# A change to a kernel

A Trainium2 kernel in Tile. Each change is traced through the code before it is run; then its result is given, and at the end why.

## The inputs

From the reference program:

~~~python
D_MODEL = 1024
BATCH = 1
SEQ = 512
DEPTH = 2
RET_HEAD_DIM = 128
RET_WIDTH = D_MODEL // 2
RET_HEADS = RET_WIDTH // RET_HEAD_DIM
HGRN_HEAD_DIM = 128
HGRN_WIDTH = D_MODEL - RET_WIDTH
HGRN_HEADS = HGRN_WIDTH // HGRN_HEAD_DIM
MIX_WIDTH = RET_WIDTH + HGRN_WIDTH
IN_WIDTHS = [RET_WIDTH] * 4 + [HGRN_WIDTH] * 5
IN_COLS = sum(IN_WIDTHS)
RET_CHUNK = 128
HGRN_CHUNK = 64
ROPE_BASE = 10000.0
N_EXPERTS = 16
CAPACITY_FACTOR = 2
EXPERT_FF = 1024
NORM_EPS = 1e-6
kernel_name = "hymba_style_retention_hgrn2_expert_choice_encoder"
_drawn_inputs = setup_inputs
def setup_inputs(seed: int = 0) -> dict:
    key = jax.random.key(seed)
    ks = jax.random.split(key, 14)
    f32 = jnp.float32
    x = jax.random.normal(ks[0], (BATCH, SEQ, D_MODEL), f32)
    norm1_g = 1.0 + 0.02 * jax.random.normal(ks[1], (DEPTH, D_MODEL), f32)
    w_in = jax.random.normal(ks[2], (DEPTH, D_MODEL, IN_COLS), f32) * D_MODEL ** -0.5
    ret_norm_g = 1.0 + 0.02 * jax.random.normal(ks[3], (DEPTH, RET_WIDTH), f32)
    hgrn_norm_g = 1.0 + 0.02 * jax.random.normal(ks[4], (DEPTH, HGRN_WIDTH), f32)
    w_out = jax.random.normal(ks[5], (DEPTH, MIX_WIDTH, D_MODEL), f32) * MIX_WIDTH ** -0.5
    lower_bounds = 0.1 * jax.random.normal(ks[6], (DEPTH, HGRN_WIDTH), f32)
    norm2_g = 1.0 + 0.02 * jax.random.normal(ks[7], (DEPTH, D_MODEL), f32)
    w_router = jax.random.normal(ks[8], (DEPTH, D_MODEL, N_EXPERTS), f32) * D_MODEL ** -0.5
    w_gate = jax.random.normal(ks[9], (DEPTH, N_EXPERTS, D_MODEL, EXPERT_FF), f32) * D_MODEL ** -0.5
    w_up = jax.random.normal(ks[10], (DEPTH, N_EXPERTS, D_MODEL, EXPERT_FF), f32) * D_MODEL ** -0.5
    w_down = jax.random.normal(ks[11], (DEPTH, N_EXPERTS, EXPERT_FF, D_MODEL), f32) * EXPERT_FF ** -0.5
    final_norm_g = 1.0 + 0.02 * jax.random.normal(ks[12], (D_MODEL,), f32)
    return {"x": x, "norm1_g": norm1_g, "w_in": w_in, "ret_norm_g": ret_norm_g,
            "hgrn_norm_g": hgrn_norm_g, "w_out": w_out, "lower_bounds": lower_bounds,
            "norm2_g": norm2_g, "w_router": w_router, "w_gate": w_gate, "w_up": w_up,
            "w_down": w_down, "final_norm_g": final_norm_g}
def setup_inputs(seed=0):
    import zlib
    import numpy as np
    out = dict(_drawn_inputs(seed))
    spreads = {}
    factors = {'ret_norm_g': 8.966,
     'hgrn_norm_g': 8.664,
     'lower_bounds': 7.022,
     'final_norm_g': 8.324,
     'norm2_g': 4.857}
    for name, (base, spread) in spreads.items():
        noise = np.random.default_rng([zlib.crc32(name.encode()), seed]).standard_normal(out[name].shape)
        drawn = base * np.exp(spread * noise) if base else spread * noise
        out[name] = __import__('jax').numpy.asarray(drawn.astype(out[name].dtype))
    for name, factor in factors.items():
        out[name] = (out[name] * factor).astype(out[name].dtype)
    return out
~~~

## The kernel

This version passes the check below. Parts that the changes do not touch are left out, as marked.

~~~python
from collections import deque
from contextlib import ExitStack
import numpy as np
import concourse.bass as bass
import concourse.tile as tile
from concourse import mybir
F32 = mybir.dt.float32
F32R = mybir.dt.float32r
BF = mybir.dt.bfloat16
U8 = mybir.dt.uint8
AF = mybir.ActivationFunctionType
OP = mybir.AluOpType
P = 128
S = 512
D = 1024
NT = S // P
ND = D // P
NH = 4
DEPTH = 2
NE = 16
CAP = 64
EPS = 1e-6
LEVELS = (1, 2, 4, 8, 16, 32, 64)
N_SLOTS = 21
PIECES = ((0, 512), (512, 256), (768, 256))
# ... lines 26 to 39 left out
    scale = P ** -0.5
# ... lines 41 to 55 left out
class Kernel:
    def __init__(self, ctx, tc, a, out, depth=DEPTH, dump=None):
        self.tc, self.nc, self.a, self.out = tc, tc.nc, a, out
        self.depth, self.dump = depth, dump or {}
        pool = lambda name, bufs, **k: ctx.enter_context(tc.tile_pool(name=name, bufs=bufs, **k))
# ... lines 61 to 73 left out
    def slot(self, shape, dt=F32):
        if not self.free:
            raise MemoryError(f"no slot: {[t.name for _, t in self.owner.values()]} {list(self.loaded)}")
        i = self.free.popleft()
        self.n += 1
        t = self.sp.tile([P] + list(shape), dt, tag=f"s{i}", name=f"s{i}_{self.n}")
        self.owner[id(t)] = (i, t)
        return t
    def put(self, *tiles):
        for t in tiles:
            i, _ = self.owner.pop(id(t))
            self.free.append(i)
    def tmp2(self, dt=F32, shape=(512,)):
        self.n += 1
        return self.t2.tile([P] + list(shape), dt, tag="t2", name=f"t2_{self.n}")
    def tmp4(self, shape=(1024,), dt=F32):
        self.n += 1
        return self.t4.tile([P] + list(shape), dt, tag="t4", name=f"t4_{self.n}")
    def small(self, shape, dt=F32, tag=None, bufs=None):
        self.n += 1
        tag = tag or "sm" + "x".join(map(str, shape))
        return self.sm.tile([P] + list(shape), dt, tag=tag, name=f"sm_{self.n}", bufs=bufs)
    def pj(self):
        self.n += 1
        return self.ps.tile([P, 512], F32, tag="pj", name=f"pj_{self.n}", bufs=4)
    def pb(self):
        self.n += 1
        return self.ps.tile([P, 512], F32, tag="pb", name=f"pb_{self.n}", bufs=4)
    def plan(self):
        a = self.a
        for l in range(self.depth):
            for g in self.GROUPS:
                for j in range(2):
                    self.wq.append((("in", l, g, j), a["w_in"][l, j * 512:(j + 1) * 512, g * 512:(g + 1) * 512]
# ... lines 108 to 112 left out
            for q in range(NE // 2):
# ... lines 114 to 118 left out
                if q < NE // 2 - 1:
                    for j in range(4):
                        for e in (2 * q, 2 * q + 1):
                            self.wq.append((("w_down", l, e, j), a["w_down"][l, e, j * 256:(j + 1) * 256, :]
                                            .rearrange("(k p) c -> p k c", p=P), [2, 1024]))
                else:
                    for i, (lo, n) in enumerate(PIECES):
                        m = 1024 // n
                        for j in range(ND // m):
                            self.wq.append((("w_down", l, i, j),
                                            [a["w_down"][l, e, j * m * P:(j + 1) * m * P, lo:lo + n]
                                             .rearrange("(k p) c -> p k c", p=P) for e in (2 * q, 2 * q + 1)],
                                            [2, m, n]))
    def pump(self, reserve=0, until=None, ahead=99, kinds=None):
        while self.wq and (kinds is None or self.wq[0][0][0] in kinds or until is not None) and ((len(self.free) > reserve and len(self.loaded) < ahead
                              and self.early() < self.EARLY) or until is not None):
            key, src, shape = self.wq.popleft()
            t = self.slot(shape)
            for i, part in enumerate(src if isinstance(src, list) else [src]):
                self.nc.sync.dma_start(t[:, i] if isinstance(src, list) else t, part)
            self.loaded[key] = t
            if key == until:
                return
    def early(self):
        return sum(1 for k in self.loaded if k[1] > self.layer)
    def take(self, key):
        if key not in self.loaded:
            self.pump(until=key)
        return self.loaded.pop(key)
    def consts(self):
        nc, a, cp = self.nc, self.a, self.cp
        self.rows = self.tmp2(shape=(P,))[:16]
        nc.sync.dma_start(self.rows, a["norm1_g"].rearrange("l (h p) -> (l h) p", p=P))
        self.ident = cp.tile([P, P], F32, name="ident")
        nc.sync.dma_start(self.ident, a["ident"])
        self.eps = cp.tile([P, 1], F32, name="eps")
        nc.vector.memset(self.eps, EPS)
        self.root()
        self.pick = cp.tile([P, 2, 32], F32, name="pick")
# ... lines 158 to 160 left out
    def norm_gain(self):
        nc = self.nc
        pt = self.pb()
        nc.tensor.transpose(pt[:, :16], self.rows, self.ident[:16, :16])
        self.cols1 = self.cp.tile([P, 16], F32, name="cols1")
        nc.vector.tensor_copy(self.cols1, pt[:, :16])
    def more_consts(self):
        nc, a, cp = self.nc, self.a, self.cp
        q = nc.gpsimd
        rows = self.tmp2(shape=(P,))[:40]
        r = 0
        for nm in ("ret_norm_g", "hgrn_norm_g", "lower_bounds", "norm2_g"):
            n = 16 if nm == "norm2_g" else 8
            q.dma_start(rows[r:r + n], a[nm].rearrange("l (h p) -> (l h) p", p=P))
            r += n
        pt = self.pb()
        nc.tensor.transpose(pt[:, :40], rows, self.ident[:40, :40])
        self.cols = cp.tile([P, 40], F32, name="cols")
        nc.vector.tensor_copy(self.cols, pt[:, :40])
        self.lmask = cp.tile([P, len(LEVELS), P], U8, name="lmask")
        lm = self.tmp4([len(LEVELS), P])
        q.dma_start(lm, a["lmask"])
        nc.gpsimd.tensor_copy(self.lmask, lm)
        for nm, shape in (("slots", [CAP]), ("slotcol", [1]), ("fold", [NE]), ("dec_k", [NH, 2])):
            t = cp.tile([P] + shape, F32, name=nm)
            setattr(self, nm, t)
            q.dma_start(t, a[nm])
        u = self.tmp2(shape=(P,))
        q.dma_start(u, a["upto"])
        self.upto, self.all = cp.tile([P, P], BF, name="upto"), cp.tile([P, P], BF, name="all")
        nc.gpsimd.tensor_copy(self.upto, u)
        nc.gpsimd.memset(self.all, 1.0)
        self.lower_bound()
    def lower_bound(self):
        nc, cp = self.nc, self.cp
        lb = cp.tile([P, 8, 4], F32, name="lbwork")
        l0, l1 = self.cols[:, 16:20], self.cols[:, 20:24]
        v = nc.vector
        v.tensor_tensor(lb[:, 0], l0, l1, op=OP.max)
        v.tensor_tensor(lb[:, 1], l0, lb[:, 0], op=OP.subtract)
        v.tensor_tensor(lb[:, 2], l1, lb[:, 0], op=OP.subtract)
        nc.scalar.activation(lb[:, 1:3], lb[:, 1:3], AF.Exp)
        v.tensor_tensor(lb[:, 3], lb[:, 1], lb[:, 2], op=OP.add)
# ... lines 204 to 206 left out
        v.tensor_tensor(lb[:, 5], lb[:, 1], lb[:, 2], op=OP.add)
        v.tensor_tensor(lb[:, 6], lb[:, 5], lb[:, 1], op=OP.subtract)
        v.tensor_scalar(lb[:, 7], lb[:, 6], -1.0, 1.0, op0=OP.mult, op1=OP.add)
        self.lb, self.omlb = lb[:, 6], lb[:, 7]
    def view(self, t, off, dims):
        return bass.AP(tensor=t.tensor, offset=t.offset + off, ap=[list(t.ap[0])] + [list(d) for d in dims])
    def squares(self, tt, part, lo, n, engine):
        nc = self.nc
        hv, s = self.h[tt // 2][:, tt % 2, lo:lo + n], self.ss[:, part, tt:tt + 1]
        junk = self.tmp2(BF)[:, :n]
        if engine is nc.scalar:
            nc.scalar.activation(junk, hv, AF.Square, accum_out=s)
        else:
            nc.vector.scalar_tensor_tensor(junk, hv, 1.0, hv, op0=OP.mult, op1=OP.mult, accum_out=s)
    def new_squares(self):
        self.ss = self.small([3, NT], tag="ss", bufs=2)
    def root(self):
        self.nc.scalar.activation(self.small([1], tag="root", bufs=1), self.eps, AF.Sqrt)
    def rstd(self, a, b, out=None):
        nc, v = self.nc, self.nc.vector
        w = self.small([4, NT], tag="rstd")[:, :, a:b]
        out = w[:, 3] if out is None else out
        v.scalar_tensor_tensor(w[:, 0], self.ss[:, 0, a:b], D * EPS, self.ss[:, 1, a:b], op0=OP.add, op1=OP.add)
        nc.scalar.activation(w[:, 1], w[:, 0], AF.Sqrt, scale=1.0 / D)
        v.reciprocal(w[:, 1], w[:, 1])
        v.tensor_tensor(w[:, 2], w[:, 1], w[:, 1], op=OP.mult)
        v.scalar_tensor_tensor(w[:, 2], w[:, 2], -0.5 / D, w[:, 0], op0=OP.mult, op1=OP.mult)
        v.scalar_tensor_tensor(out, w[:, 2], 1.5, w[:, 1], op0=OP.add, op1=OP.mult)
        return out
    def load_h(self, src):
        self.h = [self.slot([2, D]) for _ in range(2)]
        for tt in range(NT):
            self.nc.sync.dma_start(self.h[tt // 2][:, tt % 2], src[:, tt])
    def begin(self, l):
        self.mix_layer, self.nsplit, self.parts, self.wo = l, 0, {}, {}
        self.mH, self.mL = [None] * 2, [None] * 2
        self.xg = [self.slot([4, S]) for _ in range(2)]
    def turn_in(self, ks, banks):
        for tt in range(NT):
            for k, pt in zip(ks, banks):
                self.nc.tensor.transpose(pt[:, tt * P:(tt + 1) * P], self.h[tt // 2][:, tt % 2, k * P:(k + 1) * P],
                                         self.ident)
    def gain_in(self, ks, banks, engines):
        nc = self.nc
        for k, pt, e in zip(ks, banks, engines):
            x, g = self.xg[k // 4][:, k % 4], self.cols1[:, 8 * self.mix_layer + k:8 * self.mix_layer + k + 1]
            if e is nc.scalar:
                e.activation(x, pt, AF.Copy, scale=g)
            else:
                e.tensor_scalar(x, pt, g, None, op0=OP.mult)
    def norm1(self, l):
        nc, v = self.nc, self.nc.vector
        if l == 0:
            self.begin(0)
            self.new_squares()
            for tt in range(NT):
                self.squares(tt, 0, 0, 512, nc.scalar)
                self.squares(tt, 1, 512, 512, v)
            self.norm_gain()
            banks = [self.pb() for _ in range(4)] + [self.pj() for _ in range(4)]
            self.turn_in(range(ND), banks)
        r = self.rstd(0, NT)
        if l == 0:
            self.gain_in((0, 1, 2, 4, 3, 5, 6, 7), [banks[k] for k in (0, 1, 2, 4, 3, 5, 6, 7)],
                         (nc.scalar, v, nc.scalar, v, nc.scalar, v, nc.scalar, v))
        else:
            for tt in range(NT):
                nc.sync.dma_start(self.hd[:, tt], self.h[tt // 2][:, tt % 2])
        self.put(*self.h)
        pr = self.pb()
        for tt in range(NT):
            nc.tensor.matmul(pr[:, tt * P:(tt + 1) * P], lhsT=r[:, tt:tt + 1].to_broadcast([P, P]), rhs=self.ident,
                             start=True, stop=True)
        self.xH = [self.slot([4, S], F32R) for _ in range(2)]
        self.xL = [self.slot([4, S], F32R) for _ in range(2)]
        for k in range(ND):
            H, L = self.xH[k // 4][:, k % 4], self.xL[k // 4][:, k % 4]
            x = self.xg[k // 4][:, k % 4]
            v.tensor_tensor(x, x, pr, op=OP.mult)
            nc.scalar.activation(H, x, AF.Copy)
            (nc.gpsimd if k % 2 else v).tensor_tensor(L, x, H, op=OP.subtract)
            if k in (1, 3):
                self.split(k // 2)
        self.put(*self.xg)
    WAIT, RATE = 4, 0.7
    EARLY = 5
    BUDGET = (1.0, 1.0, 1.0, 1.0, 2.2, 1.2)
    GROUPS = (4, 5, 6, 7, 0, 1, 2, 3, 8)
    def split(self, upto):
        nc = self.nc
        while self.nsplit <= min(upto, 4 * len(self.GROUPS) - 1):
            i = self.nsplit
            self.nsplit += 1
            g, j, jj = self.GROUPS[i // 4], i % 4 // 2, i % 2
            if jj == 0:
                self.raw = self.take(("in", self.mix_layer, g, j))
            part = self.slot([2, 2, 512], F32R)
            wh, low = part[:, 0], part[:, 1]
            src = self.raw[:, 2 * jj:2 * jj + 2]
            nc.scalar.activation(wh, src, AF.Copy)
            e = nc.gpsimd if self.GROUPS[i // 4] in (7, 2) and i % 2 else nc.vector
            e.tensor_tensor(low, src, wh, op=OP.subtract)
            self.parts[i] = part
            if jj:
                self.put(self.raw)
    def proj(self, n, natural, evacuate):
        nc = self.nc
        pg = [self.pj() for _ in range(4)]
        for q in range(4):
            self.split(4 * n + q + 1)
            part = self.parts.pop(4 * n + q)
            wh, low = part[:, 0], part[:, 1]
            for c in range(4):
                cs = slice(c * P, (c + 1) * P)
                for k2 in range(2):
                    k = 2 * q + k2
                    H, L = wh[:, k2], low[:, k2]
                    xh, xl = self.xH[k // 4][:, k % 4], self.xL[k // 4][:, k % 4]
                    if natural:
                        ops = ((xh[:, cs], H), (xh[:, cs], L), (xl[:, cs], H))
                    else:
                        ops = ((H[:, cs], xh), (H[:, cs], xl), (L[:, cs], xh))
                    for i, (lhsT, rhs) in enumerate(ops):
                        nc.tensor.matmul(pg[c], lhsT=lhsT, rhs=rhs, start=(k == 0 and i == 0),
                                         stop=(k == ND - 1 and i == 2))
                if q == 3:
                    evacuate(c, pg[c])
                if c == 3:
                    self.put(part)
                yield
    def forget(self, l, d, c, ps):
        nc = self.nc
        F, K = self.F[c // 2][:, c % 2, d], self.K[c // 2][:, c % 2, d]
        nc.scalar.activation(F, ps, AF.Sigmoid)
        nc.scalar.activation(K, ps, AF.Sigmoid, scale=-1.0)
        if l > 0:
            lb, om = self.lb[:, c:c + 1], self.omlb[:, c:c + 1]
            nc.vector.tensor_scalar(F, F, om, lb, op0=OP.mult, op1=OP.add)
            nc.vector.tensor_scalar(K, K, om, None, op0=OP.mult)
    def silu_q(self, c, ps):
        nc = self.nc
        if c == 0:
            self.q = self.slot([NH, S])
        sg = self.tmp2()
        nc.scalar.activation(sg, ps, AF.Sigmoid)
        nc.vector.scalar_tensor_tensor(self.q[:, c], ps, P ** -0.5, sg, op0=OP.mult, op1=OP.mult)
    def copy_out(self, name, c, ps):
        if c == 0:
            setattr(self, name, self.slot([NT, 512]))
        self.nc.scalar.activation(getattr(self, name)[:, c], ps, AF.Copy)
    def gate_out(self, name, row, c, ps):
        nc = self.nc
        if c == 0:
            setattr(self, name, self.slot([NH, S]))
        sg = self.tmp2()
        nc.scalar.activation(sg, ps, AF.Sigmoid)
        nc.vector.scalar_tensor_tensor(getattr(self, name)[:, c], ps, self.cols[:, row + c:row + c + 1], sg,
                                       op0=OP.mult, op1=OP.mult)
    def rotate(self, name, c, ps):
        nc = self.nc
        if c == 0:
            setattr(self, name, self.slot([NH, S]))
        dst = getattr(self, name)[:, c]
        sw = self.tmp2()
        nc.scalar.activation(sw[0:64], ps[64:128], AF.Copy)
        nc.scalar.activation(sw[64:128], ps[0:64], AF.Copy)
        nc.vector.tensor_tensor(dst, ps, self.rope[:, 0], op=OP.mult)
        nc.gpsimd.tensor_tensor(sw, sw, self.rope[:, 1], op=OP.mult)
        nc.vector.tensor_tensor(dst, dst, sw, op=OP.add)
    def level_keys(self, kt, k0, m):
        kv = kt.rearrange("p (j two i) -> p j two i", two=2, i=m)
        for e in range(2):
            src = k0[:, 1 - e].rearrange("p (j two i) -> p j two i", two=2, i=m)[:, :, e]
            self.nc.scalar.activation(kv[:, :, e], src, AF.Copy)
        return kt
    def hgrn_pair(self, hp):
        nc, v = self.nc, self.nc.vector
        heads = (2 * hp, 2 * hp + 1)
        F, K = self.F[hp], self.K[hp]
        Q = self.slot([2, 2, S])
        AT, T, Tn, kd, kt, B = {}, {}, {}, {}, {}, {}
        for c in heads:
            hh = c % 2
            B[c] = self.slot([4, S])
            kd[c], AT[c], Tn[c] = B[c][:, 0], B[c][:, 2].rearrange("p (b t) -> p b t", b=NT), B[c][:, 3]
            v.tensor_tensor(kd[c], K[:, hh, 0], K[:, hh, 1], op=OP.add)
            v.tensor_tensor(Q[:, hh], F[:, hh], self.q[:, None, c].to_broadcast([P, 2, S]), op=OP.mult)
            kt[c] = self.level_keys(B[c][:, 1], K[:, hh], 1)
            T[c] = (F[:, hh], S)
            yield 1.75
        for c in heads:
            sc = self.pb().rearrange("p (b t) -> p b t", b=NT)
            for b in range(NT):
                bs = slice(b * P, (b + 1) * P)
                nc.tensor.matmul(sc[:, b], lhsT=kd[c][:, bs], rhs=self.q[:, c, bs], start=True, stop=True)
            v.tensor_tensor(AT[c], sc, self.ident[:, None, :].to_broadcast([P, NT, P]), op=OP.mult)
            yield 0.65
        for n, m in enumerate(LEVELS):
            J = S // (2 * m)
            for c in heads:
                hh = c % 2
                q0, k0 = Q[:, hh], K[:, hh]
                sc = self.pb().rearrange("p (b t) -> p b t", b=NT)
                for b in range(NT):
                    qv = self.view(q0, b * P, [[2 * m, P // (2 * m)], [S + m, 2], [1, m]])
# ... lines 412 to 423 left out
                n2 = S // (2 * m)
                dst, ds = (Tn[c], n2) if n % 2 == 0 else (F[:, hh], S)
                te = bass.AP(tensor=t.tensor, offset=to, ap=[list(t.ap[0]), [ts, 2], [2, J]])
                td = bass.AP(tensor=t.tensor, offset=to + 1, ap=[list(t.ap[0]), [ts, 2], [2, J]])
                dv = bass.AP(tensor=dst.tensor, offset=dst.offset, ap=[list(dst.ap[0]), [ds, 2], [1, J]])
                nc.gpsimd.tensor_tensor(dv, te, td, op=OP.mult)
                T[c] = (dst, ds)
                yield 1.9
        W = {}
        for c in heads:
            part = lambda x: x[:, :3 * P].rearrange("p (b t) -> p b t", b=3)
            W[c] = [part(B[c][:, 0]), part(B[c][:, 1]), part(F[:, c % 2, 0]), part(F[:, c % 2, 1])]
        for c in heads:
            hh = c % 2
            for d in range(2):
                pk = self.pb().rearrange("p (b t) -> p b t", b=NT)
                for i in range(3):
                    b = i + 1 - d
                    nc.tensor.transpose(pk[:, i], K[:, hh, d, b * P:(b + 1) * P], self.ident)
                nc.scalar.activation(W[c][d], pk[:, :3], AF.Copy)
            yield 0.4
        for c in heads:
            t, ts = T[c]
            self.states(W[c], self.v2, c, lambda d, b: t[:, d * ts + b:d * ts + b + 1])
            yield 1.0
        for c in heads:
            hh = c % 2
            if self.oh is None:
                self.oh = self.slot([NH, S])
            po = self.tile_outputs(W[c], self.v2, c, AT[c], Q[:, hh, 0, :3 * P], Q[:, hh, 1, P:])
            yield 0.5
            nc.scalar.activation(self.oh[:, c], po, AF.Copy)
            self.put(B[c])
        self.put(F, K, Q)
    def states(self, W, val, c, decay):
        nc, v = self.nc, self.nc.vector
        for d in (1, 0):
            pu = self.pb().rearrange("p (b t) -> p b t", b=NT)
            for i in range(3):
                b = i + 1 - d
                nc.tensor.matmul(pu[:, i], lhsT=W[d][:, i], rhs=val[:, b, c * P:(c + 1) * P], start=True, stop=True)
            st = W[2 + d]
            order = (0, 1, 2) if d else (2, 1, 0)
            nc.scalar.activation(st[:, order[0]], pu[:, order[0]], AF.Copy)
            for i0, i in zip(order, order[1:]):
                b = i + 1 - d
                v.scalar_tensor_tensor(st[:, i], st[:, i0], decay(d, b), pu[:, i], op0=OP.mult, op1=OP.add)
    def tile_outputs(self, W, val, c, AT, qb, qf):
        nc = self.nc
        po = self.pb()
        for b in range(NT):
            ops = [(val[:, b, c * P:(c + 1) * P], AT[:, b])]
            if b > 0:
                ops.append((W[3][:, b - 1], qf[:, (b - 1) * P:b * P]))
            if b < NT - 1:
                ops.append((W[2][:, b], qb[:, b * P:(b + 1) * P]))
            for i, (lhsT, rhs) in enumerate(ops):
                nc.tensor.matmul(po[:, b * P:(b + 1) * P], lhsT=lhsT, rhs=rhs, start=(i == 0), stop=(i == len(ops) - 1))
        return po
    def hgrn(self):
        for hp in range(2):
            yield from self.hgrn_pair(hp)
        self.put(self.q, self.v2)
    def head_rstd(self):
        nc = self.nc
        pn = self.pb()
        for c in range(NH):
            nc.tensor.matmul(pn[32 * c:32 * c + 32], lhsT=self.pick[:, 0], rhs=self.rsq[c], start=True, stop=c > 0)
        nc.tensor.matmul(pn[:32], lhsT=self.pick[:, 1], rhs=self.hsq, start=False, stop=True)
        self.rr = self.tmp2()
        nc.scalar.activation(self.rr, pn, AF.Sqrt, scale=1.0 / P, bias=self.eps)
        yield 1.0
        nc.vector.reciprocal(self.rr, self.rr)
        yield 3.3
    def row(self, r):
        pt = self.pb()
        g = 32 * (r // 32)
        self.nc.tensor.matmul(pt, lhsT=self.view(self.ident[g:g + 32], r, [[0, P]]), rhs=self.rr[g:g + 32], start=True,
                              stop=True)
        return pt
    def retention(self):
# ... lines 505 to 510 left out
        W, X, AT = {}, {}, {}
        def keys(c):
            sc, pk = self.pb().rearrange("p (b t) -> p b t", b=NT), self.pb().rearrange("p (b t) -> p b t", b=NT)
            X[c] = self.slot([4, 3, P])
            W[c], AT[c] = [X[c][:, i] for i in range(4)], self.tmp2(shape=(NT, P))
            for b in range(NT):
                bs = slice(b * P, (b + 1) * P)
                nc.tensor.transpose(pk[:, b], self.rk[:, c, bs], self.ident)
                nc.tensor.matmul(sc[:, b], lhsT=self.rk[:, c, bs], rhs=self.rq[:, c, bs], start=True, stop=True)
            for d in range(2):
                nc.scalar.activation(W[c][d], pk[:, 1 - d:4 - d], AF.Copy, scale=self.dec_k[:, c, 1 - d:2 - d])
            nc.vector.tensor_tensor(AT[c], sc, dec_in[:, c, None].to_broadcast([P, NT, P]), op=OP.mult)
        def states(c):
            g = float((1.0 - 2.0 ** (-5.0 - c)) ** P)
            self.states(W[c], self.rv, c, lambda d, b: g)
            q = self.rq[:, c].rearrange("p (b t) -> p b t", b=NT)
            for d in range(2):
                nc.gpsimd.tensor_tensor(W[c][d], q[:, d:d + 3], dec_q[:, c, 1 - d, None].to_broadcast([P, 3, P]),
                                        op=OP.mult)
        def out(c):
            zb, zf = (W[c][d].rearrange("p b t -> p (b t)") for d in range(2))
            po = self.tile_outputs(W[c], self.rv, c, AT[c], zb, zf)
            nc.scalar.activation(self.ro[:, c], po, AF.Copy)
            self.rsq[c] = AT[c].rearrange("p b t -> p (b t)")
            nc.scalar.activation(self.rsq[c], po, AF.Square)
            self.put(X[c])
# ... lines 537 to 568 left out
    def mix_out(self, row, c, ps):
# ... lines 570 to 577 left out
        for i in (c - 1, c) if c == NH - 1 else (c - 1,):
            if i >= 0:
                H, L = self.mH[1][:, i], self.mL[1][:, i]
# ... lines 581 to 595 left out
    def lead(self, gen, side=None, budget=0.0):
        credit = 0.0
        for _ in gen:
            self.pump(0, ahead=2, kinds=("in", "out"))
            credit += budget
            while side is not None and credit > 0.0:
                cost = next(side, None)
                if cost is None:
                    break
                credit -= cost
    def mixer(self, l):
# ... lines 607 to 618 left out
        self.hsq = self.t2.tile([P, S], F32, name=f"hsq{l}", tag="tn", bufs=1)
        hg = self.hgrn()
        B = self.BUDGET
# ... lines 622 to 625 left out
        for _ in hg:
            pass
        wo = self.wout_split(l)
        def eighth():
            yield from self.retention()
            for _ in range(4):
                yield next(wo)
        side = eighth()
        self.lead(self.proj(7, False, lambda c, ps: self.gate_out("rg", 4 * l, c, ps)), side, B[4])
        for _ in side:
            pass
        def ninth():
            yield from self.norms()
            yield from wo
        side = ninth()
        self.lead(self.proj(8, False, lambda c, ps: self.mix_out(8 + 4 * l, c, ps)), side, B[5])
        for _ in side:
# ... lines 643 to 647 left out
    def output(self, l):
# ... lines 649 to 653 left out
        rows = self.t2.tile([P, S], F32, tag="tn", name=f"rows{l}", bufs=1)
# ... lines 655 to 657 left out
        def step(credit):
            while work and next(work[0], True):
                work.popleft()
            while self.later and credit > 0.0:
                cost = next(self.later[0], None)
                if cost is None:
                    self.later.popleft()
                else:
                    credit -= cost
            return min(credit, 0.0)
        credit = 0.0
        for tt, f in ((0, 0), (1, 0), (0, 1), (1, 1), (2, 0), (2, 1), (3, 0), (3, 1)):
            ts, fs = slice(tt * P, (tt + 1) * P), slice(f * 512, (f + 1) * 512)
            po = self.pj()
            for k in range(ND):
                xh, xl = mH[k // 4][:, k % 4, ts], mL[k // 4][:, k % 4, ts]
                H, L = (w[:, k % 4] for w in self.wo[f, k // 4])
# ... lines 675 to 691 left out
    def turn(self, tt, f):
        nc = self.nc
        if f == 0:
            self.hT[tt] = self.tmp4([ND, P])
        pt = self.pb()
        for k in range(4):
            nc.tensor.transpose(pt[:, k * P:(k + 1) * P],
                                self.h[tt // 2][:, tt % 2, (4 * f + k) * P:(4 * f + k + 1) * P], self.ident)
        nc.scalar.activation(self.hT[tt][:, 4 * f:4 * f + 4], pt.rearrange("p (k t) -> p k t", k=4), AF.Copy)
        yield
    def router_weights(self, l):
        nc = self.nc
        self.g2 = self.cols[:, 24 + 8 * l:32 + 8 * l]
        raw = self.tmp2(shape=(ND, NE))
        nc.gpsimd.dma_start(raw, self.a["w_router"][l].rearrange("(k p) e -> p k e", p=P))
        self.wr = self.small([ND, 32], tag="wr", bufs=1)
        nc.gpsimd.memset(self.wr, 0.0)
        nc.gpsimd.tensor_tensor(self.wr[:, :, :NE], raw, self.g2[:, :, None].to_broadcast([P, ND, NE]), op=OP.mult)
    def affinity(self, tt):
# ... lines 711 to 713 left out
        pt = self.pb()[:, :P]
# ... lines 715 to 727 left out
        nc.scalar.activation(a, pl, AF.Exp, scale=r, bias=mx[:, 0:1], accum_out=mx[:, 1:2])
# ... lines 729 to 732 left out
        for _ in range(self.WAIT if tt < NT - 1 else 1):
            yield
        pt = self.pb()[:NE, :P]
# ... lines 736 to 739 left out
        if tt == 3:
            self.later.append(self.largest(best[:, 0, :CAP], pt))
            yield
        nc.scalar.activation(self.aff[:, tt * P:(tt + 1) * P], pt, AF.Copy)
        if tt == 1:
            self.later.append(self.largest(best[:, 0, :CAP], self.aff[:, :2 * P]))
        elif tt == 2:
            self.later.append(self.largest(best[:, 1, :CAP], best[:, 0]))
    def largest(self, dst, src):
        v = self.nc.vector
        w = self.tmp2()[:NE, :src.shape[1]]
        for i in range(CAP // 8):
            m8 = dst[:, 8 * i:8 * i + 8]
            v.max(m8, src)
            if i < CAP // 8 - 1:
                v.match_replace(w, m8, src, -1.0)
            src = w
            yield 0.25 + src.shape[1] / 400
    def select(self, l):
        nc, v = self.nc, self.nc.vector
        best = self.best
        a, b = best[:, 1, :CAP], best[:, 0, :CAP]
        last = self.small([1], tag="last", bufs=1)[:NE]
        v.tensor_tensor(a, a, self.view(b, CAP - 1, [[-1, CAP]]), op=OP.max)
        v.tensor_reduce(last, a, axis=mybir.AxisListType.X, op=OP.min)
        pt = self.pb()[:, :NE]
        nc.tensor.transpose(pt, last.to_broadcast([NE, P]), self.ident[:NE, :NE])
        G = self.small([2, NT, NE], BF, tag="G", bufs=1)
        edge = pt[:, None, :].to_broadcast([P, NT, NE])
        v.tensor_tensor(G[:, 0], self.affN, edge, op=OP.is_gt)
        v.tensor_tensor(G[:, 1], self.affN, edge, op=OP.is_equal)
        c = self.small([3, 2, NE], BF, tag="c", bufs=1)
        v.tensor_tensor(c[:, 0], G[:, :, 0], G[:, :, 1], op=OP.add)
        v.tensor_tensor(c[:, 1], c[:, 0], G[:, :, 2], op=OP.add)
        v.tensor_tensor(c[:, 2, 0], c[:, 1, 0], G[:, 0, 3], op=OP.add)
        pc = self.pb()[:, :2 * NT * NE].rearrange("p (a t e) -> p a t e", a=2, t=NT)
        mm = lambda o, w, x, start=False, stop=False: nc.tensor.matmul(o, lhsT=w, rhs=x, start=start, stop=stop)
        mm(pc, self.upto, G, start=True)
        mm(pc[:, :, 1], self.all, G[:, :, 0])
        mm(pc[:, :, 2], self.all, c[:, 0])
        mm(pc[:, :, 3], self.all, c[:, 1])
        mm(pc[:, 1], self.all, c[:, 2, 0, None].to_broadcast([P, NT, NE]), stop=True)
        pos = self.small([2, NT, NE], tag="posN", bufs=1)
        v.tensor_tensor(pos, G, pc, op=OP.mult)
        self.posN = pos[:, 0]
        v.scalar_tensor_tensor(self.posN, pos[:, 0], -1.0, pos[:, 1], op0=OP.add, op1=OP.add)
    def positions(self, l):
        nc = self.nc
        pt = self.pb()
        for tt in range(NT):
            nc.tensor.transpose(pt[:NE, tt * P:(tt + 1) * P], self.posN[:, tt], self.ident)
        nc.scalar.activation(self.pos, pt[:NE], AF.Copy)
    def gather(self, q):
        nc, v = self.nc, self.nc.vector
        oh = self.tmp2(shape=(NT, 2, CAP))
        for tt in range(NT):
            for e in range(2):
                v.tensor_scalar(oh[:, tt, e], self.slots, self.posN[:, tt, 2 * q + e:2 * q + e + 1],
                                self.r2[:, tt:tt + 1], op0=OP.is_equal, op1=OP.mult)
        yield
        xe = self.tmp4([ND, P])
        self.xe[q] = xe
        for k in range(0, ND, 2):
            pt = self.pb()
            for i in range(2):
                for tt in range(NT):
# ... lines 806 to 808 left out
            v.tensor_tensor(xe[:, k:k + 2], pt[:, :2 * P].rearrange("p (k c) -> p k c", k=2),
                            self.g2[:, k:k + 2, None].to_broadcast([P, 2, P]), op=OP.mult)
            yield
    def pair_rows(self, out, q, rows, at):
        for e in range(2):
            col = self.view(self.ident[at:at + NE], at + 2 * q + e, [[0, CAP]])
            self.nc.tensor.matmul(out[e * CAP:(e + 1) * CAP], lhsT=col, rhs=rows, start=True, stop=True)
    def where(self, q):
        nc, v = self.nc, self.nc.vector
        pp = self.pb()
        self.pair_rows(pp, q, self.pos, 32)
        ohT = self.tmp2(F32R)
        v.tensor_scalar(ohT, pp, self.slotcol, None, op0=OP.is_equal)
        pa = self.pb()
        self.pair_rows(pa, q, self.aff, 0)
        gate = self.small([1], tag="gate")
        junk = self.tmp2()
        v.scalar_tensor_tensor(junk, pa, 1.0, ohT, op0=OP.mult, op1=OP.mult, accum_out=gate)
        return ohT, gate
    def expert_pair(self, l, q, gather, before):
        nc, v = self.nc, self.nc.vector
        final = q == NE // 2 - 1
        xe = self.xe[q]
        pg = [self.pj() for _ in range(4)]
        for j in range(4):
            for n, nm in enumerate(("w_gate", "w_up")):
                W = [self.take((nm, l, 2 * q + e, j)) for e in range(2)]
                for k2 in range(2):
                    k = 2 * j + k2
                    for f in range(2):
                        for e in range(2):
                            nc.tensor.matmul(pg[n + 2 * f][e * CAP:(e + 1) * CAP], lhsT=xe[:, k, e * CAP:(e + 1) * CAP],
                                             rhs=W[e][:, k2, f * 512:(f + 1) * 512], start=(k == 0),
                                             stop=(k == ND - 1))
                self.put(*W)
                if q == 1 and j == n == 0:
                    self.acc = [self.slot([2, D]) for _ in range(2)]
                self.pump(0)
            if j == 0:
# ... lines 848 to 855 left out
            if q == 0:
                next(self.first, None)
        hid, hT = self.tmp4(), self.tmp4([ND, P])
        for f in range(2):
            hv = hid[:, f * 512:(f + 1) * 512]
            sg = self.tmp2()
            nc.scalar.activation(sg, pg[2 * f], AF.Sigmoid)
            v.tensor_tensor(sg, sg, pg[2 * f], op=OP.mult)
            v.tensor_tensor(hv, sg, pg[2 * f + 1], op=OP.mult)
        for _ in gather:
            pass
        for f in range(2):
            pt = self.pb()
            for k in range(4):
                nc.tensor.transpose(pt[:, k * P:(k + 1) * P], hid[:, (4 * f + k) * P:(4 * f + k + 1) * P], self.ident)
            nc.scalar.activation(hT[:, 4 * f:4 * f + 4], pt.rearrange("p (k c) -> p k c", k=4), AF.Copy)
        yH, yL = [], []
        def weigh(lo, n, py):
            if lo == 0:
                yH.append(self.tmp4(dt=F32R))
                yL.append(self.tmp4(dt=F32R))
            cs = slice(lo, lo + n)
            nc.scalar.activation(yH[0][:, cs], py, AF.Copy, scale=gate)
            v.scalar_tensor_tensor(yL[0][:, cs], py, gate, yH[0][:, cs], op0=OP.mult, op1=OP.subtract)
        def spread(tt, lo, n):
            cs = slice(lo, lo + n)
            pc = self.pb()[:, :n]
            for y in yH[0], yL[0]:
                nc.tensor.matmul(pc, lhsT=ohT[:, tt * P:(tt + 1) * P], rhs=y[:, cs], start=(y is yH[0]), stop=(y is yL[0]))
            dst = (self.h if q >= NE // 2 - 2 else self.acc)[tt // 2][:, tt % 2, cs]
            if q == 0:
                nc.scalar.activation(dst, pc, AF.Copy)
            else:
                v.tensor_tensor(dst, dst, pc, op=OP.add)
        def rest():
            for tt in range(NT):
                for f in range(2):
                    spread(tt, f * 512, 512)
                    yield
        if final:
            last = l == self.depth - 1
            if last:
                self.final_gain()
            else:
                self.begin(l + 1)
                self.split(1)
            self.root()
            self.new_squares()
            for i, (lo, n) in enumerate(PIECES):
                py = self.pb()[:, :n]
                m = 1024 // n
                for j in range(ND // m):
                    W = self.take(("w_down", l, i, j))
                    for k2 in range(m):
                        k = m * j + k2
                        for e in range(2):
                            nc.tensor.matmul(py[e * CAP:(e + 1) * CAP], lhsT=hT[:, k, e * CAP:(e + 1) * CAP],
                                             rhs=W[:, e, k2], start=(k == 0), stop=(k == ND - 1))
                    self.put(W)
                    self.pump(0)
                    if i > 0 and j == 1 and not last:
                        self.turn_pieces(i - 1)
                    if i > 0 and j == 0:
                        for tt in range(NT):
                            spread(tt, *PIECES[i - 1])
                            self.squares(tt, i - 1, *PIECES[i - 1], nc.scalar)
                            if last and i == 1:
                                nc.gpsimd.tensor_tensor(self.ys[tt // 2][:, tt % 2, :PIECES[0][1]], self.h[tt // 2][:, tt % 2, :PIECES[0][1]],
                                                        self.gf[:, :PIECES[0][1]], op=OP.mult)
                weigh(lo, n, py)
            v.tensor_tensor(self.ss[:, 0], self.ss[:, 0], self.ss[:, 1], op=OP.add)
            for tt in range(NT):
                spread(tt, lo, n)
                self.squares(tt, 1, lo, n, nc.scalar)
            if not last:
                self.turn_pieces(len(PIECES) - 1)
            return iter(())
        py = [self.pb() for _ in range(2)]
        for j in range(4):
            W = [self.take(("w_down", l, 2 * q + e, j)) for e in range(2)]
            for k2 in range(2):
                k = 2 * j + k2
                for f in range(2):
                    for e in range(2):
                        nc.tensor.matmul(py[f][e * CAP:(e + 1) * CAP], lhsT=hT[:, k, e * CAP:(e + 1) * CAP],
                                         rhs=W[e][:, k2, f * 512:(f + 1) * 512], start=(k == 0), stop=(k == ND - 1))
            self.put(*W)
            self.pump(0)
        if q == NE // 2 - 2:
            for tt in range(NT):
                hv = self.h[tt // 2][:, tt % 2]
                nc.gpsimd.tensor_tensor(hv, hv, self.acc[tt // 2][:, tt % 2], op=OP.add)
            self.put(*self.acc)
            self.pump(0)
        for f in range(2):
            weigh(f * 512, 512, py[f])
        return rest()
    def turn_pieces(self, i):
        lo, n = PIECES[i]
        ks = range(lo // P, (lo + n) // P)
        banks = [self.pj() for _ in ks]
        self.turn_in(ks, banks)
        self.gain_in(ks, banks, [(self.nc.scalar, self.nc.vector)[k % 2] for k in ks])
    def ffn(self, l):
        self.select(l)
        self.xe = {}
        self.first = self.gather(0)
        next(self.first)
        next(self.first)
        rest = iter(())
        n = NE // 2
        for q in range(n):
            rest = self.expert_pair(l, q, self.gather(q + 1) if q + 1 < n else iter(()), rest)
    def final_gain(self):
        self.gf = self.slot([2, D])[:, 0]
        row = self.a["final_norm_g"]
        self.nc.gpsimd.dma_start(self.gf, bass.AP(tensor=row.tensor, offset=row.offset, ap=[[0, P], [1, D]]))
        self.ys = [self.slot([2, D]) for _ in range(2)]
    def final(self):
        nc = self.nc
        out = self.out.rearrange("b (t p) d -> p (b t) d", p=P)
        n = PIECES[0][1]
        for b in range(0, NT, 2):
            r = self.rstd(b, b + 2)
            for tt in (b, b + 1):
                y, h = self.ys[tt // 2][:, tt % 2], self.h[tt // 2][:, tt % 2]
                rt = r[:, tt - b:tt - b + 1]
                nc.scalar.activation(y[:, :n], y[:, :n], AF.Copy, scale=rt)
                nc.vector.scalar_tensor_tensor(y[:, n:], h[:, n:], rt, self.gf[:, n:], op0=OP.mult, op1=OP.mult)
                nc.sync.dma_start(out[:, tt], y)
    def body(self):
        self.plan()
        self.xv = self.a["x"].rearrange("b (t p) d -> p (b t) d", p=P)
        self.hd = self.dp.tile([S, D], F32, name="hd").rearrange("(t p) d -> p t d", p=P)
# ... lines 990 to 992 left out
        for l in range(self.depth):
            self.layer = l
            self.mixer(l)
            if "mix" in self.dump and l == self.depth - 1:
                self.final_gain()
                for tt in range(NT):
                    nc = self.nc
                    nc.gpsimd.tensor_tensor(self.ys[tt // 2][:, tt % 2, :512], self.h[tt // 2][:, tt % 2, :512],
                                            self.gf[:, :512], op=OP.mult)
                break
            self.ffn(l)
        self.final()
_INS = ["x", "norm1_g", "w_in", "ret_norm_g", "hgrn_norm_g", "w_out", "lower_bounds", "norm2_g", "w_router",
        "w_gate", "w_up", "w_down", "final_norm_g"]
def body(tc, a, out, **kw):
    with ExitStack() as ctx:
        k = Kernel(ctx, tc, a, out, **kw)
        ctx.enter_context(tc.manual_schedule())
        k.body()
def kernel(**inputs):
# ... lines 1013 to 1018 left out
    for n, v in host.items():
        arrays[f"in_{n}_dram"] = v
        aps[n] = nc.dram_tensor(f"in_{n}_dram", v.shape, mybir.dt.from_np(v.dtype), kind="ExternalInput").ap()
    out = nc.dram_tensor("out_0_dram", (1, S, D), F32, kind="ExternalOutput").ap()
    with tile.TileContext(nc) as tc:
        body(tc, aps, out)
    r = run_bass_kernel_spmd(nc, [arrays], core_ids=[0])
    return r.results[0]["out_0_dram"]
~~~

## The check

Each version is built for the chip and then run in the instruction-level simulator with its race detector on. The run must end, and the outputs must be finite and agree with the reference within bounds. A version can fail by a data race, a semaphore race, a deadlock, NaN or inf, wrong values, a read of memory that it has not written, or a refusal by the build. The simulator fills memory that was never written with NaN and refuses most reads of bytes that still belong to an earlier tile. Tile gives a tile its slot at its first write; tiles of one tag take their slots in the order in which the code first writes them, while other ready work may be reordered; a deadlock over slots is found when the kernel is built.

## Change 1, to the kernel above

~~~diff
--- before.py
+++ after.py
@@ -240,54 +240,62 @@
     def begin(self, l):
         self.mix_layer, self.nsplit, self.parts, self.wo = l, 0, {}, {}
         self.mH, self.mL = [None] * 2, [None] * 2
-        self.xg = [self.slot([4, S]) for _ in range(2)]
+        self.turned = {}
     def turn_in(self, ks, banks):
         for tt in range(NT):
             for k, pt in zip(ks, banks):
                 self.nc.tensor.transpose(pt[:, tt * P:(tt + 1) * P], self.h[tt // 2][:, tt % 2, k * P:(k + 1) * P],
                                          self.ident)
-    def gain_in(self, ks, banks, engines):
-        nc = self.nc
-        for k, pt, e in zip(ks, banks, engines):
-            x, g = self.xg[k // 4][:, k % 4], self.cols1[:, 8 * self.mix_layer + k:8 * self.mix_layer + k + 1]
-            if e is nc.scalar:
-                e.activation(x, pt, AF.Copy, scale=g)
-            else:
-                e.tensor_scalar(x, pt, g, None, op0=OP.mult)
+        self.turned.update(zip(ks, banks))
+    def gain1(self, k):
+        return self.cols1[:, 8 * self.mix_layer + k:8 * self.mix_layer + k + 1]
+    def evacuate_turned(self, k, x, engine):
+        if engine is self.nc.scalar:
+            engine.activation(x, self.turned[k], AF.Copy, scale=self.gain1(k))
+        else:
+            engine.tensor_scalar(x, self.turned[k], self.gain1(k), None, op0=OP.mult)
+        self.turned[k] = (x,)
     def norm1(self, l):
         nc, v = self.nc, self.nc.vector
         if l == 0:
             self.begin(0)
             self.new_squares()
+            self.norm_gain()
+            banks = [self.pj() for _ in range(4)] + [self.pb() for _ in range(4)]
+            self.turn_in(range(ND), banks)
             for tt in range(NT):
                 self.squares(tt, 0, 0, 512, nc.scalar)
                 self.squares(tt, 1, 512, 512, v)
-            self.norm_gain()
-            banks = [self.pb() for _ in range(4)] + [self.pj() for _ in range(4)]
-            self.turn_in(range(ND), banks)
         r = self.rstd(0, NT)
         if l == 0:
-            self.gain_in((0, 1, 2, 4, 3, 5, 6, 7), [banks[k] for k in (0, 1, 2, 4, 3, 5, 6, 7)],
-                         (nc.scalar, v, nc.scalar, v, nc.scalar, v, nc.scalar, v))
+            self.evacuate_turned(4, self.tmp2(), nc.scalar)
         else:
-            for tt in range(NT):
-                nc.sync.dma_start(self.hd[:, tt], self.h[tt // 2][:, tt % 2])
-        self.put(*self.h)
+            for t in self.h:
+                nc.gpsimd.dma_start(self.hd[:, 2 * self.h.index(t):2 * self.h.index(t) + 2], t)
+            self.put(*self.h)
+        self.split(0)
         pr = self.pb()
         for tt in range(NT):
             nc.tensor.matmul(pr[:, tt * P:(tt + 1) * P], lhsT=r[:, tt:tt + 1].to_broadcast([P, P]), rhs=self.ident,
                              start=True, stop=True)
+        rb = self.tmp2()
+        nc.scalar.activation(rb, pr, AF.Copy)
         self.xH = [self.slot([4, S], F32R) for _ in range(2)]
         self.xL = [self.slot([4, S], F32R) for _ in range(2)]
         for k in range(ND):
             H, L = self.xH[k // 4][:, k % 4], self.xL[k // 4][:, k % 4]
-            x = self.xg[k // 4][:, k % 4]
-            v.tensor_tensor(x, x, pr, op=OP.mult)
+            t = self.turned.pop(k)
+            x = self.tmp2()
+            if isinstance(t, tuple):
+                v.tensor_tensor(x, t[0], rb, op=OP.mult)
+            else:
+                v.scalar_tensor_tensor(x, t, self.gain1(k), rb, op0=OP.mult, op1=OP.mult)
             nc.scalar.activation(H, x, AF.Copy)
             (nc.gpsimd if k % 2 else v).tensor_tensor(L, x, H, op=OP.subtract)
             if k in (1, 3):
                 self.split(k // 2)
-        self.put(*self.xg)
+        if l > 0:
+            self.put(self.xg)
     WAIT, RATE = 4, 0.7
     EARLY = 5
     BUDGET = (1.0, 1.0, 1.0, 1.0, 2.2, 1.2)
@@ -304,7 +312,7 @@
             wh, low = part[:, 0], part[:, 1]
             src = self.raw[:, 2 * jj:2 * jj + 2]
             nc.scalar.activation(wh, src, AF.Copy)
-            e = nc.gpsimd if self.GROUPS[i // 4] in (7, 2) and i % 2 else nc.vector
+            e = nc.gpsimd if self.GROUPS[i // 4] in (7, 2) and i % 2 or i == 0 else nc.vector
             e.tensor_tensor(low, src, wh, op=OP.subtract)
             self.parts[i] = part
             if jj:
@@ -898,7 +906,7 @@
                 self.final_gain()
             else:
                 self.begin(l + 1)
-                self.split(1)
+                self.xg = self.slot([4, S])
             self.root()
             self.new_squares()
             for i, (lo, n) in enumerate(PIECES):
@@ -953,9 +961,10 @@
     def turn_pieces(self, i):
         lo, n = PIECES[i]
         ks = range(lo // P, (lo + n) // P)
-        banks = [self.pj() for _ in ks]
-        self.turn_in(ks, banks)
-        self.gain_in(ks, banks, [(self.nc.scalar, self.nc.vector)[k % 2] for k in ks])
+        self.turn_in(ks, [(self.pb if k > 5 else self.pj)() for k in ks])
+        if i == 1:
+            for k in ks:
+                self.evacuate_turned(k, self.xg[:, k % 4], (self.nc.scalar, self.nc.vector)[k % 2])
     def ffn(self, l):
         self.select(l)
         self.xe = {}
~~~

### Trace

**Step 1. Hunks in order.**
- `begin`: two `xg` slots become the dict `self.turned`.
- `turn_in` records banks in `turned`. `gain_in` becomes `gain1` and `evacuate_turned`, which copies one bank out and stores `(x,)`.
- `norm1`, l == 0: `norm_gain` and the transposes precede the squares, k 0..3 go to `pj` and 4..7 to `pb`, and bank 4 goes to a `tmp2`.
- `norm1`, l > 0: two gpsimd DMAs write `hd`, and `put(*self.h)` moves into this branch. In both layers `split(0)` comes early, `pr` is copied to `rb`, and each `x` is a `tmp2`.
- `split`: part 0 subtracts on gpsimd.
- `expert_pair`, final pair, not last layer: one `xg` slot [4, 512] replaces `split(1)`.
- `turn_pieces`: k > 5 uses `pb`, otherwise `pj`, and only i == 1 is evacuated, into `xg[:, k % 4]`.

**Step 2. Are the layer-0 banks sufficient?** `norm_gain` writes one `pb` tile, read by `tensor_copy(self.cols1, pt[:, :16])`. The transposes then need four `pj` and four `pb`. The last `pb` tile takes the bank of `pt` after that copy, which depends only on the earlier transpose and its inputs. All eight banks are then live. `pr = self.pb()` needs a fifth `pb` slot. `evacuate_turned(4, ...)` empties the first live `pb` before `pr`'s matmul and needs `cols1`, the finished transposes and a `tmp2` slot, so `pr` gets its bank.

**Step 3. New operands of the main loop.** For k = 0, `scalar_tensor_tensor(x, t, self.gain1(k), rb, ...)` has one PSUM tensor, one SBUF tensor and a [128, 1] pointer scalar. The Trainium skill's PSUM page allows a VectorE instruction at most one PSUM tensor input, and `rb` is in SBUF, so the form is legal. For k = 4 the entry is a tuple and both inputs are SBUF. For k = 7 the input is a `pb` bank. The gpsimd subtraction for odd k reads `x` and `H`, neither in PSUM. The product (turned × gain) × r keeps its meaning.

**Step 4. Do the `tmp2` tiles suffice?** The bank-4 copy lives to k = 4, `rb` lives to k = 7, and each `x` lives through its H and L. The count of tag "t2" stands in the left-out part of `__init__`, so no failure can be shown here.

**Step 5. Who returns `h` in layer 0?** The old `put(*self.h)` ran for both layers, and the new one only for l > 0. `output` later needs `h`, and the old code could get it only by reloading, since its tiles had been put. If that unprinted reload allocates through `load_h`, two of the 21 slots stay owned for good. Dropping `xg` saves slots only inside `norm1`. Whether the hgrn or output peak then raises `MemoryError` depends on left-out lines of `mixer`, `norms`, `wout_split` and `output`. This is a real suspicion of a space refusal, but the printed lines do not total the peak.

**Step 6. The `hd` store in layer 1.** For t = h[0] the target is `hd[:, 0:2]`, for h[1] `hd[:, 2:4]`. Each source is [128, 2, 1024], matching its target. Tile tracks the store's read of `h` before the slot is reused, so `put` afterwards is safe.

**Step 7. Parts.** `split(0)` makes part 0, and `split(k // 2)` at k = 1 finds `nsplit` = 1 and does nothing. At k = 3 it makes part 1. `proj` at q = 0 asks for part 1, already present. `begin(1)` resets `parts`, and `split(0)` in layer 1 rebuilds part 0. Nothing is missing from removing the early `split(1)`.

**Step 8. Walk `turn_pieces` at the end of layer 0.** `PIECES = ((0, 512), (512, 256), (768, 256))`, and `pj` has `bufs=4`. The four `pg` tiles are read by the sigmoid and products before `hid`, so they free up.
- `turn_pieces(0)`, called during i = 1, j = 1: ks = 0, 1, 2, 3, four `pj` tiles. `i == 1` is false, so nothing evacuates them. `turned[0..3]` keeps them live.
- `turn_pieces(1)`, called during i = 2, j = 1: ks = 4, 5. Neither exceeds 5, so both ask for `pj`. These are the fifth and sixth live tiles of a four-bank tag.
- `turn_pieces(2)`: ks = 6, 7, two `pb` tiles.

**Step 9. Can any of `turned[0..3]` be read before the transpose into k = 4?** Their only readers are in `norm1(1)`, `v.scalar_tensor_tensor(x, t, self.gain1(k), rb, ...)`. That needs `rb`, which needs `pr`, which needs `matmul(pr..., lhsT=r...)`. `r` comes from `rstd(0, NT)`, over `self.ss[:, 1]` filled by `self.squares(tt, 1, lo, n, nc.scalar)` after the last `spread`. That spread needs `py` of piece 2, whose matmuls for j = 2, 3 come after `turn_pieces(1)` in the code.

**Step 10. The cycle.** The transpose for k = 4 waits for release of a `pj` bank. Release waits for the layer-1 read, which waits for `pr`, a TensorE matmul issued later. The Trainium skill's tensor page states that MATMULs start and complete in program order, and a transpose is a MATMUL, so `pr` cannot pass a transpose that stands before it on the TensorE queue. Could reordering in the build save it? The body runs under `manual_schedule`, which keeps each engine's instructions in the order written. Moving `pr` ahead would fill no gap either: the VectorE and ScalarE copies of k = 4, 5 (`evacuate_turned` into `xg`) stand before `norm1`'s reads on those queues and need those same transposes. The cycle holds.

**Step 11. Remaining places.** `xg[:, k % 4]` uses columns 0 and 1 for k = 4, 5, in bounds and written before k = 4 of `norm1` would read them. `self.put(self.xg)` at l > 0 matches the single slot. The gpsimd subtraction of part 0 has SBUF operands only.

**Step 12. Weighing.** The retained banks form a cycle provable from printed lines: six live tiles on four `pj` banks, with the release behind the blocked instructions. The unreturned `h` slots could raise a space error earlier in tracing, but its arithmetic rests on unseen lines. The forecast is a deadlock over PSUM slots, found at the build; a refusal for lack of slots is the main alternative.

Verdict before the run: it deadlocks (chance of passing: 3 in 100).

### Result

The version deadlocked.

~~~text
DeadlockException: Deadlock detected!
Tile pj_833_4922 (needed by I-4924, InstMatmult from kernel.py::247) is waiting for a slot of tag 'pj' of pool 'psum' (bufs=4); all of that tag's slots are held by pj_820_4859, pj_821_4860, pj_822_4861, pj_823_4862.
If the tiles on a line above must be live at the same time, raise bufs= for their tag or give some of them another tag.
  line 1032, in kernel: with tile.TileContext(nc) as tc:
~~~

## Trying a fix

Steps 8 to 10 found it: `pj_833_4922` is the bank for k = 4, and `pj_820_4859` to `pj_823_4862` are k = 0..3. Copying piece 0 out instead, into all four columns of `xg`, frees them before k = 4, 5 and keeps the smaller buffer.

~~~diff
--- before.py
+++ after.py
@@ -963,5 +963,5 @@
         ks = range(lo // P, (lo + n) // P)
         self.turn_in(ks, [(self.pb if k > 5 else self.pj)() for k in ks])
-        if i == 1:
+        if i == 0:
             for k in ks:
                 self.evacuate_turned(k, self.xg[:, k % 4], (self.nc.scalar, self.nc.vector)[k % 2])
~~~

The copies of k = 0..3 need only finished transposes and `cols1`, so all four `pj` banks come free. Then k = 4, 5 hold two `pj`, k = 6, 7 hold two `pb`, and `pr` is the third `pb`. Tracing reached the exit of `TileContext`, so `slot` raised no space error, the unreturned `h` included. The remaining risk is a later fault that the deadlock hid, perhaps in the unprinted reload of `h`. Chance of passing: 88 in 100.

The patched version passed the check.

The run confirms that the patch cures the fault for the check, and that no later fault lay behind it; the patched version was not run on a chip. It gives up leaving k = 0 to 3 in PSUM until `norm1`, while k = 4, 5 now stay there. "need only finished transposes and `cols1`" omits the slot of `xg`. The forecast's mention of the unprinted reload was a guess. Giving k = 4, 5 `pb` tiles in `turn_pieces` could be tried instead.

## Why change 1 failed

A tile that waits for a slot needs the readers of at least one holder to be able to finish before it. Here the VectorE readers of all four holders need `pr`, whose matmuls stand behind the waiting transpose on the TensorE queue, and `manual_schedule` keeps each engine's instructions in the order written. The limit of four comes from `bufs=4` in `pj`.

Before the change, `gain_in` in `turn_pieces` copied each bank into the eight columns of the two `xg` tiles right after `turn_in`, so no bank outlived its piece.

On a chip. The build stops while the instructions are being ordered, so no program exists and nothing reaches a chip.

The trace in hindsight. The forecast was right. Steps 8 and 10 decided it.

Step 9 is false in "matmuls for j = 2, 3 come after": piece 2 has n = 256 and m = 4, so j runs over 0 and 1 only, and its matmuls precede `turn_pieces(1)`. The last `spread` still follows, so the cycle stands.

Step 5 is false in "saves slots only inside `norm1`": `begin(l + 1)` formerly took two `xg` slots during the final expert pair, against one now. Its account of how `h` returns was a guess over left-out lines. The message is raised at the TileContext exit, so no `MemoryError` came first, and the patched version passed with the same slots. Step 4's `tmp2` doubt is settled too: the count sufficed in the patched version.

To carry over. When a change keeps PSUM tiles unevacuated for a later phase, count the tiles of that tag that are still live at each further request before their readers and compare the count with `bufs`. Where it is exceeded, check whether the readers of every holder depend on the waiting instruction or on one queued behind it.
